# A change to a kernel

A Trainium2 kernel in raw Bass. Each change is traced through the code before it is run; then its result is given, and at the end why.

## The inputs

From the reference program:

~~~python
D_MODEL = 1024
BATCH = 1
SEQ = 512
DEPTH = 1
N_MIXERS = 2
POOL_EXPAND = 2
D_POOL = POOL_EXPAND * D_MODEL
POOL_WINDOWS = (2, 4, 8, 16)
N_POOL_GROUPS = len(POOL_WINDOWS)
POOL_GROUP = D_POOL // N_POOL_GROUPS
HEAD_DIM = 64
N_HEADS = D_MODEL // HEAD_DIM
N_KV = 4
HPG = N_HEADS // N_KV
D_ATT = N_HEADS * HEAD_DIM
D_KV = N_KV * HEAD_DIM
N_BRANCH = 3
CMP_BLOCK = 32
CMP_STRIDE = 16
CMP_HIDDEN = 4 * HEAD_DIM
SEL_BLOCK = 64
SEL_TOPN = 8
WINDOW = 256
Q_BLOCK = 64
NSA_SPLITS = (D_ATT, D_KV, D_KV, D_KV, D_KV, D_KV, D_KV, D_ATT, N_BRANCH * N_HEADS)
NSA_VALUE_SLOTS = (2, 4, 6)
D_NSA_IN = sum(NSA_SPLITS)
N_POOL_LAYERS = (DEPTH + N_MIXERS - 1) // N_MIXERS
N_NSA_LAYERS = DEPTH // N_MIXERS
DN_ALPHA = (2.0 * DEPTH) ** 0.25
DN_BETA = (8.0 * DEPTH) ** -0.25
LN_EPS = 1e-5
NEG_INF = -1e30
FORCE_SCORE = 1e9
CHUNK = 64
MIX_WIDTH = D_MODEL
CONV_W = MIX_WIDTH // 2
LRU_W = MIX_WIDTH - CONV_W
N_CONV_HEADS = 8
N_LRU_HEADS = 8
CONV_HD = CONV_W // N_CONV_HEADS
def setup_inputs(seed=0):
    out = dict(first_inputs(seed))
    for name, value in second_inputs(seed + 1).items():
        if name != "x":
            out[name + "_2"] = value
    return out
def setup_inputs(seed=0):
    import zlib
    import numpy as np
    out = dict(_drawn_inputs(seed))
    spreads = {}
    factors = {'pool_scale': 8.0,
     'norm1_g_2': 5.534,
     'conv_b_b_2': 3.409,
     'b_r_2': 21.672,
     'b_i_2': 8.0,
     'gn_a_2': 52.439,
     'gn_b_2': 59.463,
     'norm2_g_2': 25.721,
     'final_g_2': 25.55}
    for name, (base, spread) in spreads.items():
        noise = np.random.default_rng([zlib.crc32(name.encode()), seed]).standard_normal(out[name].shape)
        drawn = base * np.exp(spread * noise) if base else spread * noise
        out[name] = __import__('jax').numpy.asarray(drawn.astype(out[name].dtype))
    for name, factor in factors.items():
        out[name] = (out[name] * factor).astype(out[name].dtype)
    return out
~~~

## The kernel

This version passes the check below. Parts that the changes do not touch are left out, as marked.

~~~python
import concourse.bass as bass
from concourse import mybir
from contextlib import ExitStack
P = 128
T = 512
NT = T // P
DM = 1024
KD = DM // P
WINDOWS = (2, 4, 8, 16)
NG = len(WINDOWS)
GC = 4
PAD = 16
NKP = NG * GC
ADA_W = 512
ADA_K = KD // 2
PAIRS = (2, 3, 3, 2)
PAIR0 = (0, 2, 5, 8, 10)
NPAIR = 12
ADA_RING = 2
ADA_ACC = 3
WSLOTS = 4
NIN = NG * 8
NWO = 16
NRES = 6
NSEQ = NIN + NWO - NRES
FIRST2 = NIN + NWO
NJ = 4
XR, GR, GCT, XA, GB = range(5)
HEADS = 8
TOPK = 16
NKEYS = 128
DKH = 64
RING = 8
EARLY = 3
STEPS = NT * HEADS
SLOTS = HEADS * TOPK
LN_EPS = 1e-5
EPS = 1e-6
ALPHA = 2.0 ** 0.25
LOWEST = -3.0e38
C_C, C_SCALE = 0, 8
C_CONVA, C_CONVB = 24, 36
C_CBB, C_BR, C_BI, C_LAM, C_GNA, C_GNB, NPAR = 52, 56, 60, 64, 68, 72, 76
def mixers_and_peer(nc, x, xT, par, ln_g, ln_b, w_in, w_grp, w_out, w_ada, b_ada, norm1, w_in2,
                    w_r, w_i, w_out2, norm2, w_q, keysT, experts, final_g, out):
    f32, u32, f32r = mybir.dt.float32, mybir.dt.uint32, mybir.dt.float32r
    ALU, ACT, AX = mybir.AluOpType, mybir.ActivationFunctionType, mybir.AxisListType
    with ExitStack() as ctx:
        def sb(name, shape, dt=f32):
            return ctx.enter_context(nc.sbuf_tensor(name, shape, dt))
        def sem(name):
            return ctx.enter_context(nc.semaphore(name))
        XRES = (nc.sbuf_base + 31) // 32 * 32
        xres = sb("xres", [P, NT, DM])
        ada = sb("ada", [P, 6, DM])
        LNW = (nc.sbuf_base + 31) // 32 * 32
        lnw = sb("lnw", [P, 2, DM])
        ident = sb("ident", [P, P])
        ones = sb("ones", [P, P])
        headmean = sb("headmean", [P, P])
        pars = sb("pars", [P, NPAR])
        cact = sb("cact", [P, KD])
        invcnt = sb("invcnt", [P, PAD])
        stats = sb("stats", [P, 17])
        lnst = sb("lnst", [P, NT, 12])
        lrate = sb("lrate", [P, NJ])
        lscr = sb("lscr", [P, 2, NJ])
        KB = 256
        ARENA = (nc.sbuf_base + 31) // 32 * 32
        arena = sb("arena", [P, 156 * KB])
        def view(kb, n):
            at = int(kb * KB)
            return arena[:, at:at + n]
        def parts(name, kb, slots, n):
            t = nc.alloc_sbuf_tensor_at(name, [P, slots, 2, n], f32r, offset=ARENA + int(kb * 1024))
            return t
# ... lines 77 to 110 left out
        wq = view(0, KD * DM).rearrange("p (k f) -> p k f", k=KD)
        ring = view(32, RING * 2 * DM).rearrange("p (r f) -> p r f", r=RING)
        outb = view(96, DM)
        diag = view(100, RING * P).rearrange("p (r f) -> p r f", r=RING)
        h2 = view(108, (NT + 1) * DM).rearrange("p (t f) -> p t f", t=NT + 1)
        cur = view(132, 2 * NKEYS).rearrange("p (c n) -> p c n", c=2)
# ... lines 117 to 120 left out
        idxf = view(137.5, TOPK)
        keys = view(144, HEADS * NKEYS).rearrange("p (h n) -> p h n", h=HEADS)
        h2T = lnw[:, 0, :].rearrange("p (k f) -> p k f", k=KD)
        qT = ada[:, 0, 0:2 * P].rearrange("p (a t) -> p a t", a=2)
# ... lines 125 to 127 left out
        def hl_of(n):
            if NSEQ <= n < FIRST2:
                i = n - NSEQ
                return wres_hl[:, i, :, :] if i < 4 else wres2_hl[:, i - 4, :, :]
            r = n % WSLOTS
            if r < WSLOTS - 1:
                return w_hl[:, r, :, :]
            return w_hl_lnw[:, :, :] if n < NSEQ else w_hl_top[:, :, :]
        def raw_of(n):
            if NSEQ <= n < FIRST2:
                i = n - NSEQ
                return view((76 + 8 * i if i < 4 else 60 + 8 * (i - 4)) + 4, DM)
            r = n % WSLOTS
            if r < WSLOTS - 1:
                return view(32 + 8 * r + 4, DM)
            return lnw[:, 1, :] if n < NSEQ else view(152, DM)
        def raw_arrival(n):
            if n < NSEQ:
                return raw_arr[n % WSLOTS], 16 * (n // WSLOTS + 1)
            if n < FIRST2:
                return res_arr[n - NSEQ], 16
            return raw2_arr[n % WSLOTS], 16 * ((n - FIRST2) // WSLOTS + 1)
        def mm_count(n):
            return n + 1 if n < NSEQ else n + 1 - NRES
        def ada_bank(p):
            if p >= PAIR0[NG]:
                return ps[6 + p - PAIR0[NG]]
            g = max(g for g in range(NG) if PAIR0[g] <= p)
            return ps[4 + p - PAIR0[g]]
# ... lines 157 to 165 left out
        esum = sb("esum", [P, 1])
        idx = sb("idx", [P, 2, TOPK], u32)
        ps = [ctx.enter_context(nc.psum_tensor(f"ps{i}", [P, T], f32)) for i in range(8)]
        par_in, bada_in, x_in, ln_in = map(sem, ("par_in", "bada_in", "x_in", "ln_in"))
# ... lines 170 to 184 left out
        u_ready = sem("u_ready")
        z_ready = sem("z_ready")
        m_ready = sem("m_ready")
        grp_hi, grp_lo = sem("grp_hi"), sem("grp_lo")
        grp_mm = sem("grp_mm")
        yin_ready = sem("yin_ready")
        ada_acc = sem("ada_acc")
        acc_mm = sem("acc_mm")
        ada_added = sem("ada_added")
        yout_mm = sem("yout_mm")
        h1_ready, h1_tr = sem("h1_ready"), sem("h1_tr")
        lam_exp, lam_one, lam_ln, lrate_ready = map(sem, ("lam_exp", "lam_one", "lam_ln", "lrate_ready"))
        bd_zero = sem("bd_zero")
        pads2 = sem("pads2")
        gates_mm = sem("gates_mm")
        norm_mm = sem("norm_mm")
        xr_copied, gg_ready, gc_copied, sig_ready, sq_ready = map(
            sem, ("xr_copied", "gg_ready", "gc_copied", "sig_ready", "sq_ready"))
        cx_ready, yb_ready, ya_ready, yT_ready = map(sem, ("cx_ready", "yb_ready", "ya_ready", "yT_ready"))
        v_ready = sem("v_ready")
        tanh_ready = sem("tanh_ready")
        om_ready, om_root = sem("om_ready"), sem("om_root")
        var_ready, row_ready, root_ready = sem("var_ready"), sem("row_ready"), sem("root_ready")
        rn_ready = sem("rn_ready")
        h2n_ready = sem("h2n_ready")
        y2_mm, y2_read, h2_ready, h2_tr, h2T_ready = map(
            sem, ("y2_mm", "y2_read", "h2_ready", "h2_tr", "h2T_ready"))
        q_mm, q_copied, score_mm, score_ready = map(sem, ("q_mm", "q_copied", "score_mm", "score_ready"))
        arr = [sem(f"arr{r}") for r in range(RING)]
        slot_free = sem("slot_free")
        pool_go = sem("pool_go")
        vec_go = sem("vec_go")
        best_ready, exp_ready, idx_ready = map(sem, ("best_ready", "exp_ready", "idx_ready"))
        dots_done, gelu_done, diag_ready = map(sem, ("dots_done", "gelu_done", "diag_ready"))
        tile_mm, tile_read = sem("tile_mm"), sem("tile_read")
        out_ready, out_stored, outb_free = sem("out_ready"), sem("out_stored"), sem("outb_free")
        def score_out(h, c):
            return ps[6 + c][:, h % 2 * NKEYS:(h % 2 + 1) * NKEYS]
        block = ctx.enter_context(nc.Block())
        def row_on_all(row):
            return row.rearrange("(a n) -> a n", a=1).to_broadcast([P, DM])
        @block.sync
        def _(sp):
            def load_chunk(n):
                if n < NSEQ:
                    if n >= WSLOTS:
                        sp.wait_ge(w_mm, n - WSLOTS + 1)
                elif n >= FIRST2 + WSLOTS:
                    sp.wait_ge(w_mm, mm_count(n - WSLOTS))
                if n < NIN:
                    src = w_in[n // 8, n % 8, :, :]
                elif n < FIRST2:
                    src = w_out[n - NIN, :, :]
                else:
                    src = w_in2[(n - FIRST2) // 5, (n - FIRST2) % 5, :, :]
                sp.dma_start(raw_of(n), src).then_inc(raw_arrival(n)[0], 16)
            for k in range(0, KD, 2):
                sp.dma_start(xT_s[:, k:k + 2, :], xT[k * P:(k + 2) * P, :].rearrange("(k p) t -> p k t", p=P)).then_inc(xT_in[k // 2], 16)
                if k == 0:
# ... lines 244 to 268 left out
            for e in range(2):
                r = slice(64 * e, 64 * e + 64)
                sp.dma_start(bdr[r, :, r], w_r[e, :, :, :]).then_inc(bd_in, 16)
                sp.dma_start(bdi[r, :, r], w_i[e, :, :, :]).then_inc(bd_in, 16)
            sp.dma_start(keys.rearrange("p h n -> p (h n)"), keysT).then_inc(keys_in, 16)
            for n in range(FIRST2 + WSLOTS, FIRST2 + 5 * NJ):
                load_chunk(n)
                if n == FIRST2 + 6:
                    sp.wait_ge(h1_tr, NT)
                    sp.dma_start(wout2.rearrange("p k f -> p (k f)"), w_out2).then_inc(wout2_in, 16)
            sp.wait_ge(w_mm, mm_count(FIRST2 + 5 * NJ - 1))
            sp.dma_start(wq.rearrange("p k f -> p (k f)"), w_q).then_inc(wq_in, 16)
            sp.wait_ge(h2_ready, NT)
            sp.dma_start(fing, row_on_all(final_g)).then_inc(fing_in, 16)
            with sp.Fori(0, NT, 1) as t:
                for half in range(2):
                    sp.wait_ge(out_ready, 2 * t + half + 1)
                    c = slice(half * T, (half + 1) * T)
                    sp.dma_start(out[bass.ds(t * P, P), c], outb[:, c]).then_inc(out_stored, 16)
                sp.wait_ge(out_stored, 32 * t + 32)
                sp.sem_inc(outb_free, 1)
        @block.gpsimd
        def _(pool):
            nc.gpsimd.memset(ident[:, :], 0.0).then_inc(consts, 1)
            nc.gpsimd.memset(ones[:, :], 1.0).then_inc(consts, 1)
            nc.gpsimd.iota(iota16[:, :], pattern=[[1, TOPK]], base=0, channel_multiplier=0,
                           allow_small_or_imprecise_dtypes=True).then_inc(consts, 1)
            nc.gpsimd.iota(invcnt[:, :], pattern=[[1, PAD]], base=1, channel_multiplier=0,
                           allow_small_or_imprecise_dtypes=True).then_inc(consts, 1)
            pool.wait_ge(consts, 4)
            nc.gpsimd.affine_select(out=ident[:, :], in_=ident[:, :], compare_op=ALU.not_equal, fill=1.0,
                                    base=0, pattern=[[-1, P]], channel_multiplier=1).then_inc(consts, 1)
            def load_ada(b):
                if b >= ADA_RING:
                    pool.wait_ge(ada_acc, b - ADA_RING + 1)
                pool.dma_start(adaring[:, b % ADA_RING, :, :].rearrange("p k f -> p (k f)"),
                               w_ada[b, :, :]).then_inc(ada_arr[b % ADA_RING], 16)
            def load_grp(g):
                if g:
                    pool.wait_ge(grp_mm, GC * g)
                pool.dma_start(wgrp.rearrange("p c d -> p (c d)"), w_grp[g, :, :]).then_inc(grp_arr, 16)
            pool.wait_ge(x_hi, KD)
            load_ada(0)
            load_ada(1)
            load_grp(0)
            for n in range(6):
                pool.dma_start(ada[:, n, :], row_on_all(b_ada[n * DM:(n + 1) * DM])).then_inc(bada_in, 16)
            pool.dma_start(ntmp, row_on_all(norm1)).then_inc(ntmp_in, 16)
            for b in range(ADA_RING, 2 * NPAIR):
                load_ada(b)
                for g in range(1, NG):
                    if b == 2 * PAIR0[g] + 1:
                        load_grp(g)
                if b == 2 * PAIR0[2] + 3:
                    pool.wait_ge(ada_added, 4)
                    pool.dma_start(ntmp, row_on_all(norm2)).then_inc(ntmp_in, 16)
            pool.wait_ge(yout_mm, NT)
            nc.gpsimd.memset(bdr, 0.0).then_inc(bd_zero, 1)
            nc.gpsimd.memset(bdi, 0.0).then_inc(bd_zero, 1)
            pool.wait_ge(w_mm, mm_count(FIRST2 + 5 * NJ - 1))
            with pool.Fori(0, STEPS // 2, 1) as i:
                for e in range(2):
                    pool.wait_ge(idx_ready, 2 * i + e + 1)
                    pool.sem_inc(pool_go, 1)
                    for n in range(TOPK):
                        pool.wait_ge(slot_free, 2 * TOPK * i + TOPK * e + n + 1)
                        pool.sem_inc(pool_go, 1)
                        nc.gpsimd.indirect_dma_start(
                            ring[:, n % RING, :], None, experts,
                            bass.IndirectOffsetOnAxis(ap=idx[:, e, n:n + 1], axis=0)).then_inc(arr[n % RING], 16)
        @block.tensor
        def _(pe):
            mm = nc.tensor.matmul
            def split_mm(dst, lhs, rhs, first, final):
                mm(dst, lhsT=lhs[0], rhs=rhs[0], start=first, stop=False)
                mm(dst, lhsT=lhs[0], rhs=rhs[1], start=False, stop=False)
                return mm(dst, lhsT=lhs[1], rhs=rhs[0], start=False, stop=final)
            def chunk_mm(dst, w, x_hl, tok=slice(0, T), x_ready=None):
                for k in range(KD):
                    if x_ready is not None:
                        pe.wait_ge(x_ready, k + 1)
                    c = slice(k * P, (k + 1) * P)
                    last = split_mm(dst[:, tok], (w[:, 0, c], w[:, 1, c]), (x_hl[:, k, 0, tok], x_hl[:, k, 1, tok]),
                                    k == 0, k == KD - 1)
                if tok.stop == T:
                    last.then_inc(w_mm, 1)
            pe.wait_ge(consts, 5)
            pe.wait_ge(vconsts, 1)
            def sum_ada(p):
                pe.wait_ge(ada_acc, 2 * p + 2)
                mm(ada_bank(p)[:, :], lhsT=ones[:, :], rhs=adaacc[:, p % ADA_ACC, :], start=True,
                   stop=True).then_inc(acc_mm, 1)
            for g in range(NG):
                for s in range(2 * GC):
                    pe.wait_ge(lo_ready, 8 * g + s + 1)
                    if g and s < GC:
                        pe.wait_ge(yin_ready, GC * (g - 1) + s + 1)
                    if g and s >= GC:
                        pe.wait_ge(z_ready, GC * (g - 1) + s - GC + 1)
                        if s - GC < PAIRS[g - 1]:
                            pe.wait_ge(ada_added, PAIR0[g - 1] + s - GC + 1)
                    chunk_mm(ps[s], hl_of(8 * g + s), xT_hl, x_ready=x_lo if g == 0 and s == 0 else None)
                for d in range(GC):
                    for c in range(GC):
# ... lines 373 to 381 left out
            def wout_mm(c, t, first, final):
                bank = ps[4 * (c // 8) + t]
                w = hl_of(NIN + c)
                for i in range(2):
                    k, f = 2 * (c % 8) + i, slice(i * T, (i + 1) * T)
                    tok = slice(t * P, (t + 1) * P)
                    last = split_mm(bank[:, :], (yin_hi[:, k, tok], yin_lo[:, k, tok]), (w[:, 0, f], w[:, 1, f]),
                                    first and i == 0, final and i == 1)
                return last
            for c in range(NWO - NRES):
# ... lines 392 to 404 left out
            for t in range(NT):
                for c in range(NWO - NRES, NWO):
                    if t == 0:
                        pe.wait_ge(lo_ready, NIN + c + 1)
                    last = wout_mm(c, t, False, c == NWO - 1)
                last.then_inc(yout_mm, 1)
            def transpose_h1(t):
                pe.wait_ge(h1_ready, t + 1)
                for k in range(KD):
                    bank = ps[t] if k < 4 else ps[4 + t]
                    last = nc.tensor.transpose(bank[:, (k % 4) * P:(k % 4 + 1) * P],
                                               h1tmp[:, t % 2, k * P:(k + 1) * P], ident[:, :])
                last.then_inc(h1_tr, 1)
# ... lines 418 to 425 left out
            def head_means(n):
                pe.wait_ge(sq_ready, n + 1)
                if n:
                    pe.wait_ge(rn_ready, n)
                mm(ps[7][:, :], lhsT=headmean[:, :], rhs=(sqb if n % 2 == 0 else sqa)[:, 0:T],
                   start=True, stop=True).then_inc(norm_mm, 1)
            pe.wait_ge(h1_lo, 2 * NT)
            read_by = {XR: xr_copied, GR: gg_ready, GCT: gc_copied, XA: v_ready, GB: ya_ready}
            for j in range(NJ):
                for s in range(5):
                    n = FIRST2 + 5 * j + s
                    pe.wait_ge(lo_ready, n + 1)
                    if j:
                        pe.wait_ge(read_by[s], j)
                    chunk_mm(ps[s], hl_of(n), h1T_hl, slice(T // 2 if n < first + 2 else 0, T))
                    if j and s == XR:
                        head_means(2 * j - 2)
                    if j and s == GR:
                        head_means(2 * j - 1)
                    if s == GR:
                        pe.wait_ge(bd_in, 64)
                        pe.wait_ge(cx_ready, j + 1)
                        if j:
                            pe.wait_ge(sig_ready, 2 * j)
                        mm(ps[5][:, :], lhsT=bdr[:, j, :], rhs=cx[:, 0:T], start=True, stop=True).then_inc(gates_mm, 1)
                        mm(ps[6][:, :], lhsT=bdi[:, j, :], rhs=cx[:, 0:T], start=True, stop=True).then_inc(gates_mm, 1)
            def wout2_mm(t, half, early):
                for n, k in enumerate(k for k in range(KD) if (k % NJ < NJ - 1) == early):
                    last = mm(ps[2 * t + half][:, :], lhsT=yT[:, k, t * P:(t + 1) * P],
                              rhs=wout2[:, k, half * T:(half + 1) * T], start=early and n == 0,
                              stop=not early and n == 1)
                if not early:
                    last.then_inc(y2_mm, 1)
            pe.wait_ge(yT_ready, 2 * NJ - 2)
            pe.wait_ge(wout2_in, 16)
            wout2_mm(0, 0, True)
            head_means(2 * NJ - 2)
            head_means(2 * NJ - 1)
            pe.wait_ge(gc_copied, NJ)
            pe.wait_ge(v_ready, NJ)
            wout2_mm(0, 1, True)
            wout2_mm(1, 0, True)
            pe.wait_ge(yT_ready, 2 * NJ)
            wout2_mm(0, 0, False)
            wout2_mm(0, 1, False)
            wout2_mm(1, 1, True)
            wout2_mm(1, 0, False)
            wout2_mm(1, 1, False)
            def transpose_h2(src, bank):
                for k in range(KD):
                    last = nc.tensor.transpose(ps[bank + k // 4][:, (k % 4) * P:(k % 4 + 1) * P],
                                               src[:, k * P:(k + 1) * P], ident[:, :])
                last.then_inc(h2_tr, 1)
            def query(h, bank):
                for k in range(KD):
                    last = mm(ps[bank][:, 0:P], lhsT=wq[:, k, (h % HEADS) * P:(h % HEADS + 1) * P],
                              rhs=h2T[:, k, :], start=(k == 0), stop=(k == KD - 1))
                last.then_inc(q_mm, 1)
            def score(h, bank):
                for c in range(2):
                    r = slice(DKH * c, DKH * c + DKH)
                    last = mm(ps[bank + c][:, 0:NKEYS], lhsT=qT[r, h % 2, :], rhs=keys[r, h % HEADS, :],
                              start=True, stop=True)
                last.then_inc(score_mm, 1)
            pe.wait_ge(h2_ready, 1)
            transpose_h2(h2[:, 0, :], 0)
            pe.wait_ge(wq_in, 16)
            pe.wait_ge(keys_in, 16)
            pe.wait_ge(h2T_ready, 2)
            query(0, 0)
            query(1, 1)
            pe.wait_ge(q_copied, 1)
            score(0, 6)
            pe.sem_inc(slot_free, EARLY)
            wout2_mm(2, 0, True)
            pe.wait_ge(q_copied, 2)
            pe.wait_ge(y2_read, 2)
            score(1, 2)
            wout2_mm(2, 0, False)
            wout2_mm(2, 1, True)
            wout2_mm(2, 1, False)
            pe.wait_ge(score_ready, 2)
            for half in range(2):
                for early in (True, False):
                    wout2_mm(3, half, early)
            pe.wait_ge(y2_mm, 2 * NT)
            pe.sem_inc(slot_free, RING - EARLY)
            pe.wait_ge(y2_read, NT)
            pe.sem_inc(tile_read, 2)
            pe.wait_ge(vconsts, 2)
            with pe.Fori(0, NT, 1) as t:
                pe.wait_ge(tile_read, 2 * t + 2)
                for e in range(HEADS):
                    h = e + 2
                    for n in range(TOPK):
                        pe.wait_ge(diag_ready, t * (HEADS * TOPK) + TOPK * e + n + 1)
                        for half in range(2):
                            last = mm(ps[half][:, :], lhsT=diag[:, n % RING, :],
                                      rhs=ring[:, n % RING, DM + half * T:DM + (half + 1) * T],
                                      start=(e == 0 and n == 0), stop=(e == HEADS - 1 and n == TOPK - 1))
                            if e == HEADS - 1 and n == TOPK - 1 and half == 0:
                                last.then_inc(tile_mm, 1)
                        last.then_inc(slot_free, 1)
                        if n == 1:
                            if h == HEADS:
                                pe.wait_ge(h2T_ready, 2 * t + 4)
                            query(h, 2 + h % 2)
                        if n == 4:
                            pe.wait_ge(q_copied, HEADS * t + h + 1)
                            pe.wait_ge(score_ready, 2 * HEADS * t + 2 * (h - 1))
                            for c in range(2):
                                r = slice(DKH * c, DKH * c + DKH)
                                last = mm(score_out(h, c), lhsT=qT[r, h % 2, :], rhs=keys[r, h % HEADS, :],
                                          start=True, stop=True)
                            last.then_inc(score_mm, 1)
                        if n == 5 and h == HEADS - 1:
                            pe.wait_ge(h2n_ready, t + 1)
                            transpose_h2(h2next, 2)
        @block.scalar
        def _(act):
            def hi_part(n):
                act.wait_ge(*raw_arrival(n))
                nc.scalar.copy(hl_of(n)[:, 0, :], raw_of(n)).then_inc(hi_ready, 1)
            hi_part(0)
            for k in range(KD):
# ... lines 551 to 556 left out
            def grp_hi_parts(g, *chunks):
                for c in chunks:
                    act.wait_ge(grp_arr, 16 * g + 16)
                    if g:
                        act.wait_ge(grp_mm, GC * g)
                    nc.scalar.copy(wgrp_hi[:, c, :], wgrp[:, c, :]).then_inc(grp_hi, 1)
                    act.wait_ge(m_ready, GC * g + c + 1)
                    nc.scalar.copy(pooled_hi[:, c, :], pooled[:, c, :]).then_inc(grp_hi, 1)
            for g in range(NG):
                for s in range(GC):
# ... lines 567 to 570 left out
                    nc.scalar.copy(upad[:, s, PAD:], ps[s][:, :]).then_inc(u_ready, 1)
                    if g == 0 and s == 1:
                        act.wait_ge(lam_one, 1)
                        nc.scalar.activation(lscr[:, 0, :], lscr[:, 0, :], ACT.Exp, scale=-1.0).then_inc(lam_exp, 1)
                    if g == 0 and s == 2:
                        act.wait_ge(lam_one, 2)
                        nc.scalar.activation(lscr[:, 0, :], lscr[:, 0, :], ACT.Ln).then_inc(lam_ln, 1)
# ... lines 578 to 587 left out
            def yin_hi_part(c):
                act.wait_ge(yin_ready, c + 1)
                nc.scalar.copy(yin_hi[:, c, :], yin[:, c, :]).then_inc(yin_hi_ready, 1)
# ... lines 591 to 597 left out
            def root_of_squares(row, junk, nth):
                act.wait_ge(row_ready, nth)
                nc.scalar.activation(junk, row, ACT.Square, accum_out=stats[:, 14:15])
                act.drain()
                nc.scalar.activation(stats[:, 14:15], stats[:, 14:15], ACT.Sqrt, scale=1.0 / DM,
                                     bias=stats[:, 15:16]).then_inc(root_ready, 1)
            def h1_hi_part(t):
                act.wait_ge(h1_tr, t + 1)
                for b in range(2):
                    k, tok = slice(4 * b, 4 * b + 4), slice(t * P, (t + 1) * P)
                    nc.scalar.copy(h1T_hl[:, k, 0, tok],
                                   ps[4 * b + t][:, :].rearrange("p (k f) -> p k f", k=4)).then_inc(h1_hi, 1)
# ... lines 610 to 621 left out
            def head_root(n):
                act.wait_ge(norm_mm, n + 1)
                if n:
                    act.wait_ge(yT_ready, n)
                nc.scalar.activation(rn[:, 0:T], ps[7][:, :], ACT.Sqrt, bias=stats[:, 15:16]).then_inc(rn_ready, 1)
            def next_hi(i):
                if i + 3 < 5 * NJ:
                    hi_part(FIRST2 + i + 3)
# ... lines 630 to 664 left out
            head_root(2 * NJ - 2)
            head_root(2 * NJ - 1)
            def copy_h2T(nth, bank):
                act.wait_ge(h2_tr, nth)
                for b in range(2):
                    nc.scalar.copy(h2T[:, 4 * b:4 * b + 4, :],
                                   ps[bank + b][:, :].rearrange("p (k f) -> p k f", k=4)).then_inc(h2T_ready, 1)
            def copy_q(h, bank, nth):
                act.wait_ge(q_mm, nth)
                nc.scalar.copy(qT[:, h % 2, :], ps[bank][:, 0:P]).then_inc(q_copied, 1)
            def copy_score(bank, nth):
                act.wait_ge(score_mm, nth)
                for c in range(2):
                    nc.scalar.copy(cur[:, c, :], ps[bank + c][:, 0:NKEYS]).then_inc(score_ready, 1)
            root_of_squares(xres[:, 0, :], junk2, NT + 1)
            copy_h2T(1, 0)
            root_of_squares(xres[:, 1, :], junk2, NT + 2)
            copy_q(0, 0, 1)
            copy_score(6, 1)
            copy_q(1, 1, 2)
            act.wait_ge(best_ready, 1)
            nc.scalar.activation(best[:, :], best[:, :], ACT.Exp, accum_out=esum[:, :]).then_inc(exp_ready, 1)
            act.wait_ge(idx_ready, 1)
            copy_score(2, 2)
            root_of_squares(xres[:, 2, :], junk2, NT + 3)
            root_of_squares(xres[:, 3, :], junk2, NT + 4)
            act.wait_ge(vconsts, 2)
            def act_step(step, parity, switch=None, row=None):
                for n in range(TOPK):
                    act.wait_ge(dots_done, step * TOPK + n + 1)
                    nc.scalar.activation(acts[:, parity, n:n + 1], dots[:, parity, n:n + 1], ACT.Gelu).then_inc(gelu_done, 1)
                    if n == 3:
                        copy_q(parity, 2 + parity, step + 3)
                        act.wait_ge(best_ready, step + 2)
                        nc.scalar.activation(best[:, :], best[:, :], ACT.Exp, accum_out=esum[:, :]).then_inc(exp_ready, 1)
                    if n == 6:
                        act.wait_ge(score_mm, step + 3)
                        for c in range(2):
                            nc.scalar.copy(cur[:, c, :], score_out(parity, c)).then_inc(score_ready, 1)
                    if n == 2 and row is not None:
                        root_of_squares(outb, junk2, row)
                    if n == 9 and switch is not None:
                        copy_h2T(switch + 2, 2)
            act_step(0, 0)
            act_step(1, 1)
            with act.Fori(0, NT - 1, 1) as t:
                act.wait_ge(h2_tr, t + 1)
                nc.scalar.copy(h2next, h2[:, t + 1, :]).then_inc(h2n_ready, 1)
                for e in range(2, HEADS + 2):
                    act_step(t * HEADS + e, e % 2, t if e == HEADS - 3 else None,
                             t + 2 * NT + 1 if e == HEADS + 1 else None)
            act.wait_ge(h2_tr, NT)
            nc.scalar.copy(h2next, h2[:, NT, :]).then_inc(h2n_ready, 1)
            for e in range(2, HEADS):
                act_step((NT - 1) * HEADS + e, e % 2, NT - 1 if e == HEADS - 3 else None)
            root_of_squares(outb, junk2, 3 * NT)
        @block.vector
        def _(dve):
            tt, ts, stt = nc.vector.tensor_tensor, nc.vector.tensor_scalar, nc.vector.scalar_tensor_tensor
# ... lines 724 to 732 left out
            dve.drain()
            dve.sem_inc(vconsts, 1)
            def lo_part(n):
                dve.wait_ge(hi_ready, n + 1)
                tt(hl_of(n)[:, 1, :], raw_of(n), hl_of(n)[:, 0, :].bitcast(f32), ALU.subtract).then_inc(lo_ready, 1)
# ... lines 738 to 746 left out
            lam = pars[:, C_LAM:C_LAM + NJ]
            ts(lscr[:, 1, :], lam, -1.0, None, ALU.mult)
            dve.drain()
            tt(lscr[:, 0, :], lam, lscr[:, 1, :], ALU.max).then_inc(lam_one, 1)
            dve.drain()
            ts(lscr[:, 1, :], lscr[:, 1, :], 0.0, None, ALU.max)
            def lam_tail(part):
                if part == 0:
                    dve.wait_ge(lam_exp, 1)
                    ts(lscr[:, 0, :], lscr[:, 0, :], 1.0, None, ALU.add).then_inc(lam_one, 1)
                if part == 1:
                    dve.wait_ge(lam_ln, 1)
                    tt(lrate[:, :], lscr[:, 0, :], lscr[:, 1, :], ALU.add)
                    dve.drain()
                    ts(lrate[:, :], lrate[:, :], -4.0, None, ALU.mult).then_inc(lrate_ready, 1)
            def ada_half(b):
                p, dst = b // 2, adaacc[:, b // 2 % ADA_ACC, :]
                dve.wait_ge(ada_arr[b % ADA_RING], 16 * (b // ADA_RING + 1))
                if b % 2 == 0 and p >= ADA_ACC:
                    dve.wait_ge(acc_mm, p - ADA_ACC + 1)
                for k in range(ADA_K):
                    w, ck = adaring[:, b % ADA_RING, k, :], cact[:, ADA_K * (b % 2) + k:ADA_K * (b % 2) + k + 1]
                    if b % 2 == 0 and k == 0:
                        last = ts(dst, w, ck, None, ALU.mult)
                    else:
                        dve.drain()
                        last = stt(dst, w, ck, dst, ALU.mult, ALU.add)
                last.then_inc(ada_acc, 1)
            def ada_add(p):
                dve.wait_ge(acc_mm, p + 1)
                q, c = p // 2, slice(p % 2 * ADA_W, (p % 2 + 1) * ADA_W)
                dst = ada[:, q, c]
                dve.wait_ge(bada_in, 96)
                last = tt(dst, ada_bank(p)[:, :], dst, ALU.add)
                if q in (1, 4):
                    dve.wait_ge(ntmp_in, 16 if q == 1 else 32)
                    dve.drain()
                    last = stt(dst, dst, 1.0, ntmp[:, c], ALU.add, ALU.mult)
                last.then_inc(ada_added, 1)
            def window(g, s):
# ... lines 787 to 790 left out
                for i in range(g + 1):
                    dst = wa if i % 2 == 0 else wb
                    tt(dst[:, PAD:], src[:, PAD:], src[:, PAD - shift:PAD + T - shift], ALU.add)
                    dve.drain()
                    src, shift = dst, 2 * shift
                other = wb if g % 2 == 0 else wa
                if g and s == 0:
                    dve.wait_ge(grp_mm, GC * g)
                stt(pooled[:, s, :], src[:, PAD:], 1.0 / w, upad[:, s, PAD:], ALU.mult, ALU.subtract)
# ... lines 800 to 803 left out
            def yin_lo_part(c):
                dve.wait_ge(yin_hi_ready, c + 1)
                tt(yin_lo[:, c, :], yin[:, c, :], yin_hi[:, c, :].bitcast(f32), ALU.subtract).then_inc(yin_lo_ready, 1)
            def split_grp(g, c):
                for n, (dst, src, hi) in enumerate(((wgrp_lo, wgrp, wgrp_hi), (pooled_lo, pooled, pooled_hi))):
                    dve.wait_ge(grp_hi, 2 * GC * g + 2 * c + n + 1)
                    last = tt(dst[:, c, :], src[:, c, :], hi[:, c, :].bitcast(f32), ALU.subtract)
                last.then_inc(grp_lo, 1)
            def gated(g, d):
                c = GC * g + d
                dve.wait_ge(grp_mm, c + 1)
                dve.wait_ge(z_ready, c + 1)
                stt(yin[:, c, :], ps[d][:, :], pars[:, C_SCALE + c:C_SCALE + c + 1], zs[:, d, :],
                    ALU.mult, ALU.mult).then_inc(yin_ready, 1)
            for g in range(NG):
                b = 2 * PAIR0[g]
                for s in range(GC):
                    lo_part(8 * g + s + 2)
                    if s == 0 and g:
                        for p in range(PAIR0[g - 1], PAIR0[g]):
                            ada_add(p)
                    if s:
                        window(g, s - 1)
                    if g == 0 and s >= 2:
                        lam_tail(s - 2)
                if g:
# ... lines 830 to 862 left out
            def first_half(t):
                row = xres[:, t, 0:T]
                stt(row, row, ALPHA, ps[t][:, :], ALU.mult, ALU.add)
                dve.drain()
                nc.vector.bn_stats(lnst[:, t, 0:6], row)
# ... lines 868 to 875 left out
            def inverse_root(col, nth):
                dve.wait_ge(root_ready, nth)
                nc.vector.reciprocal(stats[:, col:col + 1], stats[:, col:col + 1])
                dve.drain()
            def h1_lo_part(t):
                for b in range(2):
                    dve.wait_ge(h1_hi, 2 * t + b + 1)
                    k, tok = slice(4 * b, 4 * b + 4), slice(t * P, (t + 1) * P)
                    tt(h1T_hl[:, k, 1, tok], ps[4 * b + t][:, :].rearrange("p (k f) -> p k f", k=4),
                       h1T_hl[:, k, 0, tok].bitcast(f32), ALU.subtract).then_inc(h1_lo, 1)
# ... lines 886 to 913 left out
            dve.drain()
            dve.sem_inc(pads2, 1)
            def par(col, j):
                return pars[:, col + j:col + j + 1]
            def head_norm(n):
                j = n // 2
                y, gn, k = (gg, C_GNB, NJ + j) if n % 2 == 0 else (ya, C_GNA, j)
                dve.wait_ge(rn_ready, n + 1)
                nc.vector.reciprocal(rn[:, 0:T], rn[:, 0:T])
                dve.drain()
                stt(yT[:, k, :], y[:, 0:T], par(gn, j), rn[:, 0:T], ALU.mult, ALU.mult).then_inc(yT_ready, 1)
            def next_lo(i):
                if i < 5 * NJ:
                    lo_part(FIRST2 + i)
            for j in range(NJ):
# ... lines 929 to 955 left out
                dve.drain()
                ts(o, o, 0.0, None, ALU.max).then_inc(om_ready, 1)
                next_lo(5 * j + 5)
                dve.wait_ge(w_mm, NSEQ + 5 * j + XA + 1)
# ... lines 960 to 963 left out
                ca = ya[:, 0:T]
                ts(ca, vp[:, 0:T], pars[:, w:w + 1], None, ALU.mult)
                for k in range(1, 3):
                    dve.drain()
# ... lines 968 to 997 left out
            def key_piece(c, piece):
                dve.drain()
                if piece == 0:
                    nc.vector.max(topv[:, c, 0:8], cur[:, c, :])
                    dve.drain()
                    nc.vector.max_index(topi[:, c, 0:8], topv[:, c, 0:8], cur[:, c, :])
                if piece == 1:
                    nc.vector.match_replace(rest[:, 0:NKEYS], topv[:, c, 0:8], cur[:, c, :], LOWEST)
                    dve.drain()
                    nc.vector.max(topv[:, c, 8:16], rest[:, 0:NKEYS])
                if piece == 2:
                    nc.vector.max_index(topi[:, c, 8:16], topv[:, c, 8:16], rest[:, 0:NKEYS])
                    dve.drain()
                    ts(topf[:, c, :], topi[:, c, :], float(NKEYS) if c == 0 else 1.0, None, ALU.mult)
            def pair_piece(piece):
                dve.drain()
                if piece == 0:
                    tt(cand, topv[:, 0, :].unsqueeze(2).to_broadcast([P, TOPK, TOPK]),
                       topv[:, 1:2, :].to_broadcast([P, TOPK, TOPK]), ALU.add)
                    dve.drain()
                    nc.vector.max(best[:, 0:8], cf)
                if piece == 1:
                    nc.vector.max_index(bpos[:, 0:8], best[:, 0:8], cf)
                if piece == 2:
                    nc.vector.match_replace(rest, best[:, 0:8], cf, LOWEST)
                    dve.drain()
                    nc.vector.max(best[:, 8:16], rest)
                if piece == 3:
                    nc.vector.max_index(bpos[:, 8:16], best[:, 8:16], rest)
                    nc.vector.tensor_copy(top1[:, :], best[:, 0:1])
                if piece == 4:
                    ts(best[:, :], best[:, :], top1[:, 0:1], None, ALU.subtract).then_inc(best_ready, 1)
                    ts(ab[:, :, 0], bpos[:, :], 4, None, ALU.logical_shift_right)
                    ts(ab[:, :, 1], bpos[:, :], TOPK - 1, None, ALU.bitwise_and)
                    dve.drain()
                    nc.vector.tensor_copy(abf[:, :, :], ab[:, :, :])
            def index_piece(piece, to):
                dve.drain()
                if piece == 0:
                    tt(hot, abf[:, :, :].unsqueeze(3).to_broadcast([P, TOPK, 2, TOPK]),
                       iota16[:, :].unsqueeze(1).unsqueeze(1).to_broadcast([P, TOPK, 2, TOPK]), ALU.is_equal)
                if piece == 1:
                    tt(hot, hot, topf[:, :, :].unsqueeze(1).to_broadcast([P, TOPK, 2, TOPK]), ALU.mult)
                if piece == 2:
                    nc.vector.tensor_reduce(idxf, hot.rearrange("p k c a -> p k (c a)"), AX.X, ALU.add)
                if piece == 3:
                    nc.vector.tensor_copy(idx[:, to, :], idxf).then_inc(idx_ready, 1)
            def gate_piece(to):
                nc.vector.reciprocal(esum[:, :], esum[:, :])
                dve.drain()
                ts(gate[:, to, :], best[:, :], esum[:, 0:1], None, ALU.mult)
                dve.drain()
            dve.wait_ge(score_ready, 2)
# ... lines 1051 to 1068 left out
            dve.drain()
            dve.sem_inc(vconsts, 1)
            dve.sem_inc(outb_free, 1)
            nc.vector.tensor_copy(h2cur, h2[:, 0, :])
            dve.drain()
            def output(t, piece):
                c = slice(piece % 2 * T, (piece % 2 + 1) * T)
                if piece < 2:
                    if piece == 0:
                        dve.wait_ge(outb_free, t + 1)
                        dve.sem_inc(vec_go, 1)
                        dve.wait_ge(tile_mm, t + 1)
                    else:
                        dve.wait_ge(slot_free, (t + 1) * SLOTS + RING)
                    tt(outb[:, c], ps[piece][:, :], ada[:, 5, c], ALU.mult).then_inc(tile_read, 1)
                elif piece < 4:
                    dve.drain()
                    last = tt(outb[:, c], outb[:, c], xres[:, t, c], ALU.add)
                    if piece == 3:
                        last.then_inc(row_ready, 1)
                else:
                    if piece == 4:
                        dve.wait_ge(fing_in, 16)
                        inverse_root(14, t + 3 * NT + 1)
                    stt(outb[:, c], outb[:, c], stats[:, 14:15], fing[:, c], ALU.mult, ALU.mult).then_inc(out_ready, 1)
            beside = {(0, 1): (0, 1), (0, 7): (2,), (0, 15): (3,), (1, 7): (4,), (1, 15): (5,)}
            def two_steps(s0, done=None):
                for e in range(2):
                    step = s0 + e
                    for n in range(TOPK):
                        dve.wait_ge(arr[n % RING], step * (16 * TOPK // RING) + 16 * (n // RING + 1))
                        urow = ring[:, n % RING, 0:DM]
                        nc.vector.tensor_tensor_reduce(
                            out=urow, in0=urow, in1=h2cur, scale=1.0, scalar=0.0, op0=ALU.mult,
                            op1=ALU.add, accum_out=dots[:, e, n:n + 1]).then_inc(dots_done, 1)
                        if n < 3:
                            pair_piece(n + 2)
                        elif n < 7:
                            index_piece(n - 3, 1 - e)
                        elif n == 7:
                            dve.wait_ge(exp_ready, step + 2)
                            dve.sem_inc(vec_go, 1)
                            gate_piece(1 - e)
                        else:
                            if n == 8:
                                dve.wait_ge(score_ready, 2 * step + 6)
                                dve.sem_inc(vec_go, 1)
                            if n < 14:
                                key_piece((n - 8) // 3, (n - 8) % 3)
                            else:
                                pair_piece(n - 14)
                        dve.wait_ge(gelu_done, step * TOPK + n + 1)
                        ts(diag[:, n % RING, :], ident[:, :], acts[:, e, n:n + 1], gate[:, e, n:n + 1],
                           ALU.mult, ALU.mult).then_inc(diag_ready, 1)
                        if done is not None:
                            for piece in beside.get((e, n), ()):
                                output(done, piece)
            two_steps(0)
            with dve.Fori(0, NT - 1, 1) as t:
                with dve.Fori(0, HEADS // 2 - 1, 1) as i:
                    two_steps(t * HEADS + i * 2 + 2)
                dve.drain()
                nc.vector.tensor_copy(h2cur, h2[:, t + 1, :])
                dve.drain()
                two_steps(t * HEADS + HEADS, done=t)
            with dve.Fori(0, HEADS // 2 - 1, 1) as i:
                two_steps(i * 2 + (NT - 1) * HEADS + 2)
            for piece in range(6):
                output(NT - 1, piece)
_OUT = (1, T, DM)
def kernel(**inputs):
    import numpy as np
    import concourse.bacc as bacc
    from concourse.bass_utils import run_bass_kernel_spmd
    a = {k: np.asarray(v) for k, v in inputs.items()}
    def channels(v):
        v = v.reshape(-1, v.shape[-1] // P, P)
        return v.transpose(2, 1, 0).reshape(P, -1)
    def k_major(w):
        return w.reshape(-1, P, w.shape[-1]).transpose(1, 0, 2).reshape(P, -1)
    w_in = a["pool_w_in"][0].reshape(KD, P, 2, NG, GC, P)
    w_in = w_in.transpose(3, 2, 4, 1, 0, 5).reshape(NG, 2 * GC, P, DM)
    w_in2 = a["w_in_2"][0].reshape(KD, P, 5, NJ, P)
    w_in2 = w_in2[:, :, [3, 4, 1, 2, 0]].transpose(3, 2, 1, 0, 4).reshape(NJ, 5, P, DM)
    w_ada = a["w_ada_2"][0].reshape(2, ADA_K, P, NPAIR, ADA_W).transpose(3, 0, 2, 1, 4).reshape(2 * NPAIR, P, ADA_K * ADA_W)
    arrays = {
        "x": a["x"][0],
        "xT": a["x"][0].T,
        "par": np.concatenate([
            channels(a["c_2"]), channels(a["pool_scale"]), channels(a["conv_a_w_2"][0]),
            channels(a["conv_b_w_2"][0]), channels(a["conv_b_b_2"]), channels(a["b_r_2"].reshape(1, -1)),
            channels(a["b_i_2"].reshape(1, -1)), channels(a["lru_lambda_2"].reshape(1, -1)), channels(a["gn_a_2"]),
            channels(a["gn_b_2"])], axis=1),
        "ln_g": a["ln_g"][0], "ln_b": a["ln_b"][0],
        "w_in": w_in,
        "w_grp": a["pool_w_grp"][0].reshape(NG, GC, P, T).transpose(0, 2, 1, 3).reshape(NG, P, GC * T),
        "w_out": a["pool_w_out"][0].reshape(8, 2, P, 2, T).transpose(3, 0, 2, 1, 4).reshape(NWO, P, DM),
        "w_ada": w_ada,
        "b_ada": a["b_ada_2"][0], "norm1": a["norm1_g_2"][0],
        "w_in2": w_in2,
        "w_r": a["w_r_2"][0].reshape(NJ, 2, 64, 64).transpose(1, 2, 0, 3),
        "w_i": a["w_i_2"][0].reshape(NJ, 2, 64, 64).transpose(1, 2, 0, 3),
        "w_out2": k_major(a["w_out_2"][0]), "norm2": a["norm2_g_2"][0],
        "w_q": k_major(a["w_q_2"][0]),
        "keysT": a["sub_keys_2"][0].transpose(1, 3, 0, 2).reshape(P, HEADS * NKEYS),
        "experts": np.concatenate([a["expert_u_2"][0], a["expert_v_2"][0]], axis=1),
        "final_g": a["final_g_2"],
    }
    nc = bacc.Bacc("TRN2", target_bir_lowering=False, num_devices=1)
    feeds, args = {}, []
    for name, v in arrays.items():
        v = np.ascontiguousarray(v)
        feeds[f"in_{name}"] = v
        args.append(nc.dram_tensor(f"in_{name}", v.shape, mybir.dt.from_np(v.dtype), kind="ExternalInput").ap())
    args.append(nc.dram_tensor("out_x", (T, DM), mybir.dt.float32, kind="ExternalOutput").ap())
    mixers_and_peer(nc, *args)
    r = run_bass_kernel_spmd(nc, [feeds], core_ids=[0])
    return r.results[0]["out_x"].reshape(_OUT)
~~~

## The check

Each version is built for the chip and then run in the instruction-level simulator with its race detector on. The run must end, and the outputs must be finite and agree with the reference within bounds. A version can fail by a data race, a semaphore race, a deadlock, NaN or inf, wrong values, a read of memory that it has not written, or a refusal by the build. The simulator fills memory that was never written with NaN and refuses most reads of bytes that still belong to an earlier tile.

## Change 1, to the kernel above

~~~diff
--- before.py
+++ after.py
@@ -42,7 +42,7 @@
 C_CONVA, C_CONVB = 24, 36
 C_CBB, C_BR, C_BI, C_LAM, C_GNA, C_GNB, NPAR = 52, 56, 60, 64, 68, 72, 76
 def mixers_and_peer(nc, x, xT, par, ln_g, ln_b, w_in, w_grp, w_out, w_ada, b_ada, norm1, w_in2,
-                    w_r, w_i, w_out2, norm2, w_q, keysT, experts, final_g, out):
+                    w_r, w_i, w_out2, norm2, w_q, keysT, expert_u, expert_v, final_g, out):
     f32, u32, f32r = mybir.dt.float32, mybir.dt.uint32, mybir.dt.float32r
     ALU, ACT, AX = mybir.AluOpType, mybir.ActivationFunctionType, mybir.AxisListType
     with ExitStack() as ctx:
@@ -211,6 +211,7 @@
             sem, ("y2_mm", "y2_read", "h2_ready", "h2_tr", "h2T_ready"))
         q_mm, q_copied, score_mm, score_ready = map(sem, ("q_mm", "q_copied", "score_mm", "score_ready"))
         arr = [sem(f"arr{r}") for r in range(RING)]
+        v_arr = [sem(f"v_arr{r}") for r in range(RING)]
         slot_free = sem("slot_free")
         pool_go = sem("pool_go")
         vec_go = sem("vec_go")
@@ -326,16 +327,28 @@
             nc.gpsimd.memset(bdr, 0.0).then_inc(bd_zero, 1)
             nc.gpsimd.memset(bdi, 0.0).then_inc(bd_zero, 1)
             pool.wait_ge(w_mm, mm_count(FIRST2 + 5 * NJ - 1))
-            with pool.Fori(0, STEPS // 2, 1) as i:
+            def gather_pair(i, opens):
                 for e in range(2):
                     pool.wait_ge(idx_ready, 2 * i + e + 1)
                     pool.sem_inc(pool_go, 1)
                     for n in range(TOPK):
-                        pool.wait_ge(slot_free, 2 * TOPK * i + TOPK * e + n + 1)
+                        k = TOPK * e + n
+                        if opens and k < RING:
+                            pool.wait_ge(slot_free, k + 1)
+                        else:
+                            pool.wait_ge(dots_done, 2 * TOPK * i + (k - RING + 1))
                         pool.sem_inc(pool_go, 1)
                         nc.gpsimd.indirect_dma_start(
-                            ring[:, n % RING, :], None, experts,
+                            ring[:, n % RING, 0:DM], None, expert_u,
                             bass.IndirectOffsetOnAxis(ap=idx[:, e, n:n + 1], axis=0)).then_inc(arr[n % RING], 16)
+                        pool.wait_ge(slot_free, 2 * TOPK * i + (k + 1))
+                        pool.sem_inc(pool_go, 1)
+                        nc.gpsimd.indirect_dma_start(
+                            ring[:, n % RING, DM:], None, expert_v,
+                            bass.IndirectOffsetOnAxis(ap=idx[:, e, n:n + 1], axis=0)).then_inc(v_arr[n % RING], 16)
+            gather_pair(0, True)
+            with pool.Fori(1, STEPS // 2, 1) as i:
+                gather_pair(i, False)
         @block.tensor
         def _(pe):
             mm = nc.tensor.matmul
@@ -518,6 +531,7 @@
                 for e in range(HEADS):
                     h = e + 2
                     for n in range(TOPK):
+                        pe.wait_ge(v_arr[n % RING], t * (HEADS * TOPK // RING * 16) + 16 * (TOPK // RING * e + n // RING + 1))
                         pe.wait_ge(diag_ready, t * (HEADS * TOPK) + TOPK * e + n + 1)
                         for half in range(2):
                             last = mm(ps[half][:, :], lhsT=diag[:, n % RING, :],
@@ -1117,6 +1131,8 @@
                                 key_piece((n - 8) // 3, (n - 8) % 3)
                             else:
                                 pair_piece(n - 14)
+                        dve.wait_ge(slot_free, step * TOPK + n + 1)
+                        dve.sem_inc(vec_go, 1)
                         dve.wait_ge(gelu_done, step * TOPK + n + 1)
                         ts(diag[:, n % RING, :], ident[:, :], acts[:, e, n:n + 1], gate[:, e, n:n + 1],
                            ALU.mult, ALU.mult).then_inc(diag_ready, 1)
@@ -1171,7 +1187,7 @@
         "w_out2": k_major(a["w_out_2"][0]), "norm2": a["norm2_g_2"][0],
         "w_q": k_major(a["w_q_2"][0]),
         "keysT": a["sub_keys_2"][0].transpose(1, 3, 0, 2).reshape(P, HEADS * NKEYS),
-        "experts": np.concatenate([a["expert_u_2"][0], a["expert_v_2"][0]], axis=1),
+        "expert_u": a["expert_u_2"][0], "expert_v": a["expert_v_2"][0],
         "final_g": a["final_g_2"],
     }
     nc = bacc.Bacc("TRN2", target_bir_lowering=False, num_devices=1)
~~~

### Trace

1. The diff, hunk by hunk.
 - Signature: `experts` becomes `expert_u`, `expert_v`, both DRAM inputs.
 - Semaphores: eight new ones, `v_arr[r]`.
 - Pool: the loop body becomes `gather_pair(i, opens)`. Each entry now has two gathers: u into `ring[:, n % RING, 0:DM]` on `arr`, and v into `ring[:, n % RING, DM:]` on `v_arr`. Waits are on `dots_done` and `slot_free`. Pair 0 is peeled and the `Fori` starts at 1.
 - PE: one new wait on `v_arr` before the `diag_ready` wait.
 - DVE: new wait on `slot_free` and a `vec_go` increment before the `gelu_done` wait.
 - Host: two arrays instead of the concatenation.

2. Do argument order and shapes agree? The dictionary has `keysT`, `expert_u`, `expert_v`, `final_g`, matching the signature. The old row was 2·DM with u first; DVE reads `0:DM` and PE reads `DM + half * T` onward. Each new destination is DM wide and each source row is DM wide. Together the two gathers fill both halves under the same slot, so every byte read has a writer.

3. U-half reuse. Call the global entry K = 32i + k. The user of slot K % 8 before K is dot K-8, which reads `urow` and also writes it (`out=urow`). Pool waits `dots_done >= 32i + k - 7`.
 - Pair 0, k = 8: value 1, so dot 0 is complete.
 - Pair 1, k = 0: value 25, so dots 0..24 are complete, and the previous slot-0 entry is 24.
 - Pair 15, k = 31: value 504, so dot 503 = 511-8 is complete.
 DVE alone increments `dots_done`, one per dot. Every trip matches.

4. V-half reuse. `slot_free` gets 3, then 5, then one per entry's second matmul. Pool waits `slot_free >= 32i + k + 1`. For K = 8 that is 9, so matmul 0 is complete. For K = 511 it is 512, giving 504 matmuls, the last of them entry 503. The final inc sits on the `half == 1` matmul, and TensorE matmuls complete in program order, so both halves' reads are over.

5. First fill of the arena. The ring at 32..96 KiB overlays earlier weights. For K < 8 both u and v wait `slot_free >= k + 1`: slots 0..2 need the early 3, slots 3..7 need the further 5, posted after `y2_mm`. Later u gathers skip `slot_free`, but they come only after entries in the same slot already passed it. No earlier owner is exposed.

6. PE's `v_arr` count. `HEADS * TOPK // RING * 16` is 256 per tile. Entry (e=0, n=0), t=0: 16. Entry (0, 8): 32. Entry (e=7, n=15), t=0: 16·(14+1+1) = 256. First entry of t=1: 272. Last of t=3: 1024. Each slot receives 64 v gathers times 16 = 1024, so the last wait is met exactly.

7. Can two DMAs share a completion semaphore in flight? V gather K+8 goes out after matmul K, which waited for v gather K in full. U gather K+8 goes out after dot K, which waited `arr` in full. One transfer per semaphore each time; partial counts of 16 cannot mix. `slot_free` is incremented by PE alone, and its two bulk increments precede the loop.

8. What did the old arrival imply for DVE? `arr` for K once implied `slot_free >= K + 1`, hence matmul K-8 had finished reading `diag[:, n % RING, :]`. The u gather no longer implies that. The new `dve.wait_ge(slot_free, step * TOPK + n + 1)` sits before the diag write; at K = 8 it asks 9, i.e. matmul 0 done. For K < 8, where the bytes of `diag` had earlier owners, DVE's own wait for all of `y2_mm` before `two_steps(0)` covers them.

9. Do other readers lose an implied order? `cur` is rewritten by ACT after `score_mm` and after `dots_done` of n = 6, past DVE's reads at n = 8..13 of the preceding step. `h2T` is rewritten after `h2_tr`, which PE issues after query 7. `output` waits `tile_mm` and `slot_free >= (t+1)*128 + 8` itself. `dots`/`acts` use `gelu_done` and `dots_done`. None of these leaned on the v gather.

10. Is there a cycle? Pool order is u(K), v(K), u(K+1). v(K) needs matmul K-8; that needs v(K-8) and diag K-8; that needs dot K-8 and matmul K-16. Dot K needs u(K), hence v(K-1) issued, hence matmul K-9. All edges point to smaller entries. Step s+1 indices come at n = 6 of step s, requiring dots up to 16s+6 only. ACT at n = 3 waits for `q_mm`, which PE issues after matmul 16s+1, whose diag needs gelu n = 1, already done. At a tile boundary, pieces 0 and 1 run after the diag at n = 1; they need matmuls through 128t+127, whose diags and v gathers precede. PE's `tile_read` wait is released by those pieces. No cycle closes.

11. `idx` reuse. At n = 6 of step s, `index_piece(3, 1 - e)` rewrites the columns that step s-1's gathers read. Have all v gathers of step s-1 finished? The latest `slot_free` wait before that point is at n = 5: value 16s+6, i.e. 16s-2 matmuls, last entry 16s-3. So by the `slot_free` wait alone v gathers 16s-2 and 16s-1 may still be moving data. With s = 1 these are entries 14 and 15.

12. Does moving data still need `idx`? DVE has waited `arr` for u gather 16s+6, which Pool issued after v gathers 16s-2 and 16s-1. The Trainium skill's DMA page says the descriptors on this path are computed by Q7 cores on GpSimd and carry resolved addresses; the SDMA engines then only drain them. So the index is consumed in descriptor generation on Pool, and the completed later u gather had its descriptors generated later by that software. Pool also waited on `slot_free` for v(16s+5) in between. The index read is therefore before the rewrite on this account. If the detector instead charges the index read to DMA completion, the wait on `arr` for u gather 16s+6, or another wait that DVE has passed, would have to cover those two v gathers. The printed code does not settle that attribution.

13. Opening trips and neighbours. Pair 0 with a Python `i = 0` gives plain integers; the loop covers i = 1..15, totalling 16 pairs, 32 steps. The `idx_ready` values run 1, 2, then 3..32. The new `pool_go` and `vec_go` counts have no printed waiter. Gathers stay on GpSimd, the legal issuer for indirect DMA, and write SBUF from DRAM. No SBUF space is added.

14. Weighing. Slot reuse, counts, diag protection and liveness all close on every trip. The riskiest access is v gather 16s-1 reading `idx` against the write at n = 6; it closes through the wait on `arr` for u gather 16s+6. A data race is the alternative. The forecast leans to a pass.

Verdict before the run: it passes the check (chance of passing: 62 in 100).

### Result

The version passed the check. It also gave the right result on a Trainium2 chip.

## Why change 1 passed

A near version failed with a semaphore race:

~~~text
SemaphoreRace: DVE (I-8129) increments semaphore 213:dots_done from 8 to 9 and is not ordered after Pool (I-378)'s wait for it >= 4, which can be met by PE (I-2985) (incremented it to 8) and also by this update: on hardware the wait may pass after either.
~~~

From that version to this one (the hunks that bear on the fault; one other is left out):

~~~diff
--- before.py
+++ after.py
@@ -328,19 +328,26 @@
             nc.gpsimd.memset(bdi, 0.0).then_inc(bd_zero, 1)
             pool.wait_ge(w_mm, mm_count(FIRST2 + 5 * NJ - 1))
-            with pool.Fori(0, STEPS // 2, 1) as i:
+            def gather_pair(i, opens):
                 for e in range(2):
                     pool.wait_ge(idx_ready, 2 * i + e + 1)
                     pool.sem_inc(pool_go, 1)
                     for n in range(TOPK):
-                        pool.wait_ge(dots_done, 2 * TOPK * i + TOPK * e + n + 1)
+                        k = TOPK * e + n
+                        if opens and k < RING:
+                            pool.wait_ge(slot_free, k + 1)
+                        else:
+                            pool.wait_ge(dots_done, 2 * TOPK * i + (k - RING + 1))
                         pool.sem_inc(pool_go, 1)
                         nc.gpsimd.indirect_dma_start(
                             ring[:, n % RING, 0:DM], None, expert_u,
                             bass.IndirectOffsetOnAxis(ap=idx[:, e, n:n + 1], axis=0)).then_inc(arr[n % RING], 16)
-                        pool.wait_ge(slot_free, 2 * TOPK * i + TOPK * e + n + 1)
+                        pool.wait_ge(slot_free, 2 * TOPK * i + (k + 1))
                         pool.sem_inc(pool_go, 1)
                         nc.gpsimd.indirect_dma_start(
                             ring[:, n % RING, DM:], None, expert_v,
                             bass.IndirectOffsetOnAxis(ap=idx[:, e, n:n + 1], axis=0)).then_inc(v_arr[n % RING], 16)
+            gather_pair(0, True)
+            with pool.Fori(1, STEPS // 2, 1) as i:
+                gather_pair(i, False)
         @block.tensor
         def _(pe):
@@ -504,5 +511,4 @@
             score(0, 6)
             pe.sem_inc(slot_free, EARLY)
-            pe.sem_inc(dots_done, EARLY)
             wout2_mm(2, 0, True)
             pe.wait_ge(q_copied, 2)
@@ -518,5 +524,4 @@
             pe.wait_ge(y2_mm, 2 * NT)
             pe.sem_inc(slot_free, RING - EARLY)
-            pe.sem_inc(dots_done, RING - EARLY)
             pe.wait_ge(y2_read, NT)
             pe.sem_inc(tile_read, 2)
@@ -701,5 +706,5 @@
             def act_step(step, parity, switch=None, row=None):
                 for n in range(TOPK):
-                    act.wait_ge(dots_done, step * TOPK + RING + n + 1)
+                    act.wait_ge(dots_done, step * TOPK + n + 1)
                     nc.scalar.activation(acts[:, parity, n:n + 1], dots[:, parity, n:n + 1], ACT.Gelu).then_inc(gelu_done, 1)
                     if n == 3:
~~~

The easiest place to break is the wait that opens ring slots. The u gather needs two facts: for entries 0 to 7, that PE has released the arena bytes; afterwards, that dot K-8 is done. This version keeps them on separate counters. `if opens and k < RING: pool.wait_ge(slot_free, k + 1)` handles the first eight. `pool.wait_ge(dots_done, 2 * TOPK * i + (k - RING + 1))` handles the rest, and only DVE increments `dots_done`.

The near version merged them. PE added `EARLY` and `RING - EARLY` to `dots_done` while DVE added one per dot, and Pool waited for `n + 1` from the start. Its wait for >= 4 (entry 3) was meant for PE's second increment, from 3 to 8. Dot 0 needs only its own gather, so DVE's increment is not ordered after that wait. With 3 already posted, one dot would also make 4, before PE released slots 3 to 7. The reported race shows that no left-out DVE line orders dot 0's increment after PE's second one, which would also have made it safe. The rule is that an increment the wait did not count, but by which it can also be met, must be ordered after the wait or after the increments it counted; the message reports a breach of it.

Diag reuse is held separately by `dve.wait_ge(slot_free, step * TOPK + n + 1)`. The hunks shown do not say whether the near version had this line, and its message does not mention `diag`.

The trace in hindsight. The forecast was right. Steps 3 to 5 decided it: "DVE alone increments `dots_done`" and the `slot_free` wait for the first eight entries are exactly what the near version lacked. Step 8 rightly closes diag reuse and step 10 liveness. Recounts agree: 504 for the last u gather, 512 for the last v gather, 1024 for `v_arr`, 16s+6 at n = 5. Step 12 is partly inference: the skill gives Q7 descriptor generation. The pass shows that the checker found the `idx` rewrite ordered after v gathers 16s-2 and 16s-1; the right result on the chip supports it but does not by itself prove an order.

To carry over. When one DMA is split so that its halves wait on different consumers, check for each new wait that every increment it does not count, but by which it can also be met, is ordered after the wait or after the increments it counts, above all where an initial credit from another engine is added to the same semaphore. Check also which buffers, such as `diag` here, the old combined arrival protected.
